# A change to a kernel

A Trainium2 kernel in Tile. Each change is traced through the code before it is run; then its result is given, and at the end why.

## The inputs

From the reference program:

~~~python
D_MODEL = 1024
BATCH = 1
SEQ = 1024
DEPTH = 1
DEC_BATCH = 8
DEC_SEQ = 16
PAST_LEN = 512
CHUNK = 64
BAND_CHUNKS = 8
WINDOW = BAND_CHUNKS * CHUNK
ATT_HEADS = 16
ATT_HEAD_DIM = 64
ATT_WIDTH = ATT_HEADS * ATT_HEAD_DIM
MAX_REL = 256
SSD_WIDTH = 2 * D_MODEL
SSD_HEAD_DIM = 64
SSD_HEADS = SSD_WIDTH // SSD_HEAD_DIM
SSD_GROUPS = 4
SSD_STATE = 128
CONV_WIDTH = 4
CONV_CH = SSD_WIDTH + 2 * SSD_GROUPS * SSD_STATE
N_BRANCH = 2
EPS = 1e-6
IN_SIZES = (ATT_WIDTH, ATT_WIDTH, ATT_WIDTH, ATT_WIDTH, SSD_WIDTH, CONV_CH, SSD_HEADS, N_BRANCH * D_MODEL)
IN_DIM = sum(IN_SIZES)
IN_SPLITS = tuple(int(v) for v in np.cumsum(IN_SIZES)[:-1])
kernel_name = "hybrid_chunkband_ssd_streaming_step"
_drawn_inputs = setup_inputs
def setup_inputs(seed: int = 0) -> dict:
    key = jax.random.key(seed)
    ks = jax.random.split(key, 32)
    f32 = jnp.float32
    rows = min(WINDOW, PAST_LEN)
    nrm = lambda k, shp, sc: jax.random.normal(k, shp, f32) * sc
    dt0 = jnp.exp(jax.random.uniform(ks[20], (DEPTH, SSD_HEADS), f32, np.log(1e-3), np.log(1e-1)))
    return {
        "x_prompt": nrm(ks[0], (BATCH, SEQ, D_MODEL), 1.0),
        "x_sample": nrm(ks[1], (DEC_BATCH, DEC_SEQ, D_MODEL), 1.0),
        "c_prompt": nrm(ks[2], (BATCH, D_MODEL), 1.0),
        "c_sample": nrm(ks[3], (DEC_BATCH, D_MODEL), 1.0),
        "cache_k": nrm(ks[4], (DEPTH, DEC_BATCH, rows, ATT_HEADS, ATT_HEAD_DIM), 1.0),
        "cache_v": nrm(ks[5], (DEPTH, DEC_BATCH, rows, ATT_HEADS, ATT_HEAD_DIM), 1.0),
        "state_conv": nrm(ks[6], (DEPTH, DEC_BATCH, CONV_WIDTH - 1, CONV_CH), 1.0),
        "state_ssm": nrm(ks[7], (DEPTH, DEC_BATCH, SSD_HEADS, SSD_HEAD_DIM, SSD_STATE), 0.5),
        "norm_g": 1.0 + nrm(ks[8], (DEPTH, D_MODEL), 0.02),
        "w_ada": nrm(ks[9], (DEPTH, D_MODEL, 3 * D_MODEL), 0.5 * D_MODEL ** -0.5),
        "b_ada": nrm(ks[10], (DEPTH, 3 * D_MODEL), 0.01),
        "w_in": nrm(ks[11], (DEPTH, D_MODEL, IN_DIM), D_MODEL ** -0.5),
        "q_norm_g": 1.0 + nrm(ks[12], (DEPTH, ATT_HEAD_DIM), 0.02),
        "k_norm_g": 1.0 + nrm(ks[13], (DEPTH, ATT_HEAD_DIM), 0.02),
        "rel_bias": nrm(ks[14], (DEPTH, ATT_HEADS, 2 * MAX_REL + 1), 0.1),
        "w_att_proj": nrm(ks[15], (DEPTH, ATT_WIDTH, D_MODEL), ATT_WIDTH ** -0.5),
        "conv_w": nrm(ks[16], (DEPTH, CONV_WIDTH, CONV_CH), CONV_WIDTH ** -0.5),
        "conv_b": nrm(ks[17], (DEPTH, CONV_CH), 0.01),
        "dt_bias": dt0 + jnp.log(-jnp.expm1(-dt0)),
        "a_log": jnp.log(jax.random.uniform(ks[18], (DEPTH, SSD_HEADS), f32, 1.0, 16.0)),
        "d_skip": 1.0 + nrm(ks[19], (DEPTH, SSD_HEADS), 0.1),
        "ssd_norm_g": 1.0 + nrm(ks[21], (DEPTH, SSD_WIDTH), 0.02),
        "w_ssd_proj": nrm(ks[22], (DEPTH, SSD_WIDTH, D_MODEL), SSD_WIDTH ** -0.5),
        "w_out": nrm(ks[23], (DEPTH, D_MODEL, D_MODEL), D_MODEL ** -0.5),
    }
def setup_inputs(seed=0):
    import zlib
    import numpy as np
    out = dict(_drawn_inputs(seed))
    spreads = {}
    factors = {'cache_k': 8.0,
     'cache_v': 7.56,
     'q_norm_g': 8.0,
     'k_norm_g': 2.81,
     'rel_bias': 8.0,
     'conv_b': 3.789,
     'd_skip': 4.985,
     'ssd_norm_g': 8.0}
    for name, (base, spread) in spreads.items():
        noise = np.random.default_rng([zlib.crc32(name.encode()), seed]).standard_normal(out[name].shape)
        drawn = base * np.exp(spread * noise) if base else spread * noise
        out[name] = __import__('jax').numpy.asarray(drawn.astype(out[name].dtype))
    for name, factor in factors.items():
        out[name] = (out[name] * factor).astype(out[name].dtype)
    return out
~~~

## The kernel

This version passes the check below. Parts that the changes do not touch are left out, as marked.

~~~python
from contextlib import ExitStack
import concourse.bass as bass
import concourse.tile as tile
from concourse import mybir
from concourse._compat import with_exitstack
F32 = mybir.dt.float32
F32R = mybir.dt.float32r
U16 = mybir.dt.uint16
F16 = mybir.dt.float16
AF = mybir.ActivationFunctionType
ALU = mybir.AluOpType
P = 128
D = 1024
KT = D // P
NP = 1024
NB = 8
NS = 16
NT = NP + NB * NS
G3 = NT // 3
NH = 16
HD = 64
NU = NH // 2
NPAIR = 16
NG = 4
PPG = NPAIR // NG
NCV = 24
HALO = 3
RW = HALO + NP + NB * (HALO + NS)
EPS = 1e-6
AHEAD = 2
GATED = (0, 1, 2, 5, 6, 9, 10, 11, 13, 14)
BIG = -1e30
TURN = 9000
COLS = 53184
QCOLS = 1024
VCOLS = 6 * 1024
RCOLS = 16 * NT + 4 * 1024 + 1280 + 32
FCOLS = COLS - RCOLS - QCOLS - VCOLS
NQ = 3 * P
NQL = NQ + 32
C_ID, C_U, C_UB, C_ONE, C_BLK, C_BM, C_SEL, C_S4, C_BM4 = 0, 128, 256, 384, 512, 640, 648, 680, 712
NCONST = 716
PARAMS = [("norm_g", KT), ("b_ada", 24), ("conv_w", NCV * 4), ("conv_b", NCV), ("qk_g", 2), ("dskip", NPAIR),
          ("ssd_g", NPAIR), ("dt_bias", 32), ("a_log", 32)]
NPAR = sum(w for _, w in PARAMS)
class NoSlot(Exception):
    pass
class Arena:
    def __init__(self, base, cols):
        self.base = base
        self.cols = cols
        self.live = {}
        self.freed = []
        self.tags = {}
        self.clock = 0
        self.now = [0.0]
    def set_layout(self, start, spec):
        slots = {}
        at = start
        for tag, n, size in spec:
            slots[tag] = []
            for _ in range(n):
                slots[tag].append((at, size))
                at += size
        assert at <= self.cols, at
        return slots
    def alloc(self, slots, tag, cols, cold=None):
        best = None
        for at, size in slots[tag]:
            assert cols <= size, (tag, cols, size)
            if any(a < at + size and at < a + s for a, s in self.live.items()):
                continue
            age = 0
            warm = False
            for a, s, t, x, w in self.freed:
                if a < at + size and at < a + s:
                    age = max(age, t)
                    warm = warm or x == cold and self.now[0] < w + 25000
            if warm:
                continue
            if best is None or age < best[0]:
                best = (age, at, size)
        if best is None:
            raise NoSlot(f"{tag}: {sorted(self.live.items())}")
        _, at, size = best
        self.live[at] = size
        self.tags[at] = tag
        return at
    def release(self, at):
        size = self.live.pop(at)
        self.clock += 1
        self.freed = [x for x in self.freed if not (at <= x[0] and x[0] + x[1] <= at + size)]
        self.freed.append((at, size, self.clock, self.tags[at], self.now[0]))
class Buf:
    def __init__(self, arena, at, cols):
        self.arena, self.at, self.cols = arena, at, cols
        v = arena.base[:, at:at + cols]
        if v.dtype == F32R:
            self.r, self.ap = v, v.bitcast(F32)
        else:
            self.ap = v
    def free(self):
        self.arena.release(self.at)
@with_exitstack
def trunk_kernel(ctx: ExitStack, tc: tile.TileContext, h):
    nc = tc.nc
    sb = ctx.enter_context(tc.tile_pool(name="sb", bufs=1))
    psd = ctx.enter_context(tc.tile_pool(name="psd", bufs=3, space=bass.MemoryType.PSUM))
    psg = ctx.enter_context(tc.tile_pool(name="psg", bufs=3, space=bass.MemoryType.PSUM))
    pss = ctx.enter_context(tc.tile_pool(name="pss", bufs=1, space=bass.MemoryType.PSUM))
    drp = ctx.enter_context(tc.tile_pool(name="drp", bufs=1, space=bass.MemoryType.DRAM))
    base = sb.tile([P, FCOLS], F32, name="arena")
    arena = Arena(base, FCOLS)
    rbase = sb.tile([P, RCOLS], F32R, name="rarena")
    rarena = Arena(rbase, RCOLS)
    class Part:
        def __init__(self, name, cols, side):
            self.name, self.cols, self.side = name, cols, side
            self.arena, self.pool = Arena(None, cols), None
        def phase(self, name, dtype):
            assert not self.arena.live
            self.close()
            with tc.using_default_side(self.side):
                self.pool = tc.tile_pool(name=f"{self.name}_{name}", bufs=1)
                self.arena.base = self.pool.__enter__().tile([P, self.cols], dtype, name=f"{self.name}a_{name}")
        def close(self):
            if self.pool is not None:
                self.pool.__exit__(None, None, None)
# ... lines 129 to 134 left out
    def nm(s):
        uid[0] += 1
        return f"{s}{uid[0]}"
    def pg(cols=512):
        return psg.tile([P, 512], F32, tag="g", name=nm("g"))[:, :cols]
    fixed = [0]
    def fix(cols):
        a = fixed[0]
        fixed[0] += cols
        return base[:, a:a + cols]
    cst = fix(NCONST)
    cpar = fix(NPAR)
    par, at = {}, 0
# ... lines 148 to 150 left out
    sel_r = rbase[:, RCOLS - 32:]
    silc = fix(KT * 32)
    modt = fix(24 * 9)
    amod = fix(KT * 9)
    cwh, cbh = par["conv_w"], par["conv_b"]
    nega = fix(32)
# ... lines 157 to 171 left out
    XW = 3 * 288 + 2 * 256
    L_RAW = arena.set_layout(fixed[0], [("raw", 2, 1024)])
    L_ATT = arena.set_layout(Z0, [("Q", 1, 16 * P), ("T", 5, NT), ("S", 10, 640), ("U", 2, 640), ("K", 4, 512), ("q", 1, 256), ("d", 1, 256),
                                  ("k", 1, 128), ("p", 1, 128), ("n", 2, 36 + 3 * 16), ("t", 6, 14)])
    L_ATT["Z"] = L_ATT["T"][2:]
    L_SSD = arena.set_layout(Z0, [("X", 1, XW), ("R", 2, 1184), ("t", 8, 36), ("pad", 1, 576), ("T", 9, NT), ("Y", 1, 1184), ("H", 1, 1024),
                                  ("g", 3, G3)])
    L_HEAD = dict(L_SSD, T=[x for x in L_SSD["T"] if x[0] + x[1] <= Z0 + 7 * NT])
    L_START = arena.set_layout(Z0, [("T", 11, NT), ("ada", 5, 1024), ("e", 2, 256)])
    L_TAIL = arena.set_layout(Z0, [("T", 15, NT)])
    L_SM = arena.set_layout(Z0 + 15 * NT, [("e", 2, 384)])
    L_H = rarena.set_layout(H0, [("h", 16, NT)])
    L_W = rarena.set_layout(W0, [("w", 4, 1024)])
    L_WA = rarena.set_layout(W0, [("w", 2, 1024)])
    L_QR = rarena.set_layout(W0 + 2 * 1024, [("q", 3, 1024)])
    L_Q = qarena.set_layout(0, [("q", 1, 1024)])
    L_ST = rarena.set_layout(W0 + 4 * 1024, [("b", 4, P), ("s", 2, P), ("x", 2, 2 * P)])
    L_W3 = varena.set_layout(0, [("w", 2, 3 * 1024)])
    L_W7 = varena.set_layout(0, [("w", 2, 7 * NQL)])
    L_QS = qarena.set_layout(0, [("ada", 1, 1024)])
    L_VA = varena.set_layout(0, [("ada", 6, 1024)])
    L_VT = varena.set_layout(0, [("T", 5, 1184)])
    v_open = [False]
    def alloc(lay, tag, cols, cold=None):
        if lay is L_Q:
            try:
                return alloc(L_QR, tag, cols)
            except NoSlot:
                pass
        if lay is L_SSD and tag == "H":
            try:
                return Buf(qarena, qarena.alloc(L_QS, "ada", cols), cols)
            except NoSlot:
                pass
        if lay is L_Q or lay is L_QS:
            return Buf(qarena, qarena.alloc(lay, tag, cols), cols)
        if lay is L_W3 or lay is L_W7 or lay is L_VT or lay is L_VA:
            return Buf(varena, varena.alloc(lay, tag, cols), cols)
        if lay is L_H or lay is L_W or lay is L_WA or lay is L_QR or lay is L_ST:
            return Buf(rarena, rarena.alloc(lay, tag, cols, cold), cols)
        if (lay is L_SSD or lay is L_HEAD or lay is L_TAIL) and tag == "T" or lay is L_HEAD and tag == "Y":
            if v_open[0]:
                try:
                    return alloc(L_VT, "T", cols)
                except NoSlot:
                    pass
        return Buf(arena, arena.alloc(lay, tag, cols), cols)
# ... lines 219 to 221 left out
    def walloc(lay, tag, cols):
        while True:
            try:
                return alloc(lay, tag, cols)
            except NoSlot as x:
                blocked[0] = str(x)
                yield None
# ... lines 229 to 250 left out
    late = tc.keep_in_program_order
    att_d = drp.tile([NU, P, NT], F32, name="att_d")
    y_d = drp.tile([NPAIR, P, NT], F32, name="y_d")
    acs_d = drp.tile([32, NT], F32, name="acs_d")
    eacs_d = drp.tile([32, NT], F32, name="eacs_d")
    gate_d = drp.tile([16, P, NT], F32, name="gate_d")
    def rsqrt_small(v):
        late(nc.gpsimd.memset(v[2], -0.5))
        nc.gpsimd.tensor_tensor(v[1], v[0], v[2], ALU.pow)
        for _ in range(2):
            nc.gpsimd.tensor_tensor(v[2], v[1], v[1], ALU.mult)
            nc.gpsimd.tensor_tensor(v[2], v[2], v[0], ALU.mult)
            nc.gpsimd.tensor_scalar(v[2], v[2], -0.5, 1.5, ALU.mult, ALU.add)
            nc.gpsimd.tensor_tensor(v[1], v[1], v[2], ALU.mult)
    jobs, parts = [], []
    wraw, wsplit = {}, {}
    loaded = [0]
    hold = [False]
    def job(*raw):
        jobs.append([len(parts) + i for i in range(len(raw))])
        parts.extend(raw)
    def w_ahead():
        while not hold[0] and loaded[0] < len(parts) and len(wraw) < 2:
            b = alloc(L_RAW, "raw", 1024)
            x = parts[loaded[0]]
            dma(b.ap[:, :x.shape[1]], x)
            wraw[loaded[0]] = b
            loaded[0] += 1
# ... lines 279 to 298 left out
        wsplit[i][2] = j + 1
        w_ahead()
    def w_split_last(i, keep):
        n = NQL
        if i not in wsplit:
            hi = alloc(L_W7, "w", 7 * n)
            wsplit[i] = [hi, alloc(L_W7, "w", 7 * n), 0]
        hi, lo, j = wsplit[i]
        if j == 3:
            row = alloc(L_WA, "w", 1024)
            wsplit[i].append(row)
        w_ahead()
        b = wraw.pop(jobs[i][j])
        pieces = [(hi.r, hi.ap, lo.r, 2 * j * n, 0, 2 * n if j < 3 else n)]
        if j == 3:
            pieces.append((row.r, row.ap, row.r[:, n:], 0, n, n))
        for h_, f_, l_, o, r, w in pieces:
            keep(nc.scalar.activation(h_[:, o:o + w], b.ap[:, r:r + w], AF.Copy))
            keep(nc.vector.tensor_tensor(l_[:, o:o + w], b.ap[:, r:r + w], f_[:, o:o + w], ALU.subtract))
        b.free()
        wsplit[i][2] = j + 1
        w_ahead()
    def w_left(i):
        return i < len(jobs) and (i not in wsplit or wsplit[i][2] < len(jobs[i]))
    def get_w(i):
        while w_left(i):
            w_split(i)
        return wsplit[i][:2]
    def w_wait(i):
        while w_left(i):
            try:
                w_split(i)
            except NoSlot as x:
                blocked[0] = str(x)
                yield None
        return wsplit[i][:2]
    def w_next(i, keep=lambda x: x):
        if w_left(i + 1):
            try:
                w_split(i + 1, keep, "q")
            except NoSlot:
                pass
    def w_done(i):
        hi, lo = wsplit.pop(i)[:2]
        if i not in handed:
            hi.free()
            lo.free()
    handed = set()
    def w_over(i, k):
        c = {3: slice(0, 512), 5: slice(512, 768), 7: slice(768, 1024)}[k]
        if k == 3:
            w_next(i)
            if i + 1 >= len(jobs) or i + 1 in wsplit or len(jobs[i]) > 1 or len(jobs[i + 1]) > 1 or jobs[i + 1][0] not in wraw:
                return
            handed.add(i)
            wsplit[i + 1] = wsplit[i][:2] + [1]
        elif i not in handed:
            return
        hi, lo, _ = wsplit[i + 1]
        b = wraw[jobs[i + 1][0]]
        nc.scalar.activation(hi.r[:, c], b.ap[:, c], AF.Copy)
        nc.vector.tensor_tensor(lo.r[:, c], b.ap[:, c], hi.ap[:, c], ALU.subtract)
        if k == 7:
            wraw.pop(jobs[i + 1][0]).free()
            w_ahead()
    widx = [0]
    att_left = [2 * NU]
    job(h["wall"][0])
    for u in range(NU - 1):
        job(*(h["wall"][1 + 4 * u + i] for i in range(3)))
        job(h["wall"][4 + 4 * u])
    job(*(h["wlast"][i] for i in range(4)))
    jobs_att = [len(jobs)]
    for x in [h["wall"][i] for i in range(29, 85)] + [h["watt"][i] for i in range(8)] + [h["wssd"][i] for i in range(16)] \
            + [h["wout"][i] for i in range(8)]:
        job(x)
    def dense(ops, evict, nk=KT, outs=1, last=False, wide=False, order=(0, 1, 2), other=False):
        i = widx[0]
        widx[0] += 1
        hi, lo = yield from w_wait(i)
        if len(jobs[min(i + 1, len(jobs) - 1)]) > 3:
            w_next(i)
        def mm(ps, o, g, k, parts=(0, 1)):
            tok = slice(g * G3, (g + 1) * G3)
            wc = slice((k * outs + o) * P, (k * outs + o + 1) * P)
            kh, kl = ops[k]
            if 0 in parts:
                nc.tensor.matmul(ps, hi.r[:, wc], kh.r[:, tok], start=k == 0, stop=False)
                nc.tensor.matmul(ps, hi.r[:, wc], kl.r[:, tok], start=False, stop=False)
            if 1 in parts:
                nc.tensor.matmul(ps, lo.r[:, wc], kh.r[:, tok], start=False, stop=k == nk - 1)
        for o in range(outs):
            if wide or (last and o == outs - 1):
                if wide or other:
                    acc = [pg(G3) for _ in range(3)]
                else:
                    acc = [psd.tile([P, G3], F32, tag="d", name=nm("d")) for _ in range(3)]
                for k in range(nk):
                    while len(ops) <= k:
                        blocked[0] = "operand"
                        yield None
                    for g in range(3):
                        mm(acc[g], o, g, k)
                        if k == nk - 1:
                            yield from evict(o, g, slice(g * G3, (g + 1) * G3), acc[g]) or ()
                        yield 3 * 162.5
                    if last and o == outs - 1:
                        for x in ops[k]:
                            x.free()
                    if k == 2 and o == 0:
                        w_next(i)
                continue
            for g in order:
                ps = psd.tile([P, G3], F32, tag="d", name=nm("d"))
                for k in range(nk):
                    while len(ops) <= k:
                        blocked[0] = "operand"
                        yield None
                    mm(ps, o, g, k)
                    if nk == KT and g == order[-1] and k in (3, 5, 7):
                        w_over(i, k)
                    yield 3 * 162.5
                yield from evict(o, g, slice(g * G3, (g + 1) * G3), ps) or ()
                if o == 0 and (g == 0 or len(jobs[min(i + 1, len(jobs) - 1)]) > 1):
                    w_next(i)
        w_done(i)
    def dense_tok(evict):
        i = widx[0]
        widx[0] += 1
        hi, lo = yield from w_wait(i)
        n = NQ if len(jobs[i]) == 3 else NQL
        for t in range(9):
            ps = pg(n) if i == 1 and t == 2 else psd.tile([P, n], F32, tag="d", name=nm("d"))
            tok = slice(t * P, (t + 1) * P)
            ks = [7, 0, 1, 2, 3, 4, 5, 6] if n == NQL and t == 8 else range(KT)
            for j, k in enumerate(ks):
                if n == NQL and k == 7:
                    row = wsplit[i][3]
                    wh, wl = row.r[:, :n], row.r[:, n:2 * n]
                else:
                    wh, wl = hi.r[:, k * n:(k + 1) * n], lo.r[:, k * n:(k + 1) * n]
                kh, kl = hops[k]
                nc.tensor.matmul(ps, kh.r[:, tok], wh, start=j == 0, stop=False)
                nc.tensor.matmul(ps, kh.r[:, tok], wl, start=False, stop=False)
                nc.tensor.matmul(ps, kl.r[:, tok], wh, start=False, stop=j == KT - 1)
                yield 3 * 173.0 * n / NQ
                if n == NQL and t == 8 and k == 7:
                    row.free()
                    w_next(i, late)
            yield from evict(t, ps)
            if t in (2, 4, 6):
                w_next(i, late)
        w_done(i)
    ct_ = alloc(L_START, "e", 256)
    dma(ct_.ap, h["cT"])
    xs_in = []
    for k in range(KT):
        b = alloc(L_START, "T", NT)
        dma(b.ap, h["xT"][k])
        xs_in.append(b)
    dma(cst, h["const"])
    dma(cpar, h["par"])
    wada = []
    def ada_load(k):
        ws = [alloc(L_VA if 2 < k < 6 else L_QS if (k, i) == (2, 1) else L_START, "ada", 1024) for i in range(2)]
        for i, w in enumerate(ws):
            dma(w.ap, h["wada1"][k][:, i * 1024:(i + 1) * 1024])
        wada.append(ws)
    ada_load(0)
    w01 = [alloc(L_W, "w", 1024) for _ in range(2)]
    wsplit[0] = w01 + [1]
    hold[0] = True
    wraw[0] = alloc(L_RAW, "raw", 1024)
    dma(wraw[0].ap, parts[0])
    loaded[0] = 1
    for k in range(1, 6):
        ada_load(k)
    nc.vector.memset(eps1, EPS)
    late(nc.scalar.activation(silc, ct_.ap, AF.Tanh, scale=0.5))
    late(nc.scalar.activation(eps2, eps1, AF.Sqrt))
    late(nc.vector.scalar_tensor_tensor(silc, silc, 1.0, ct_.ap, ALU.add, ALU.mult))
    ct_.free()
    late(nc.vector.tensor_scalar(silc, silc, 0.5, None, ALU.mult))
    hhi = [alloc(L_H, "h", NT) for _ in range(KT)]
    hlo = [alloc(L_H, "h", NT) for _ in range(KT)]
    hops = list(zip(hhi, hlo))
    m3 = modt.rearrange("p (j b) -> p j b", b=9)
    a3 = amod.rearrange("p (j b) -> p j b", b=9)
    s3 = silc.rearrange("p (j b) -> p j b", b=32)
    groups = [slice(g * G3, (g + 1) * G3) for g in range(3)]
    NO = 48
    acc = alloc(L_START, "T", NT)
    sq = [alloc(L_START, "T", NT) for _ in range(2)]
    pa = pg(9 * NO)
    pf = pg()
    late(nc.scalar.activation(acc.ap, xs_in[0].ap, AF.Square))
    FILL = {3: ((True, 384, (0, 1, 2, 3, 4, 5)),),
            4: ((False, 512, (0, 1, 2, 3)),),
            5: ((True, 512, (4, 4, 4, 5)),),
            6: ((True, 288, (0, 1, 2, 3, 4, 5)),),
            7: ((False, 384, (0, 1, 2, 3)), (False, 256, (4, 5, 4, 5)), (True, 384, (6, 7, 6, 7)))}
    fill = [alloc(L_W, "w", 1024), alloc(L_RAW, "raw", 1024)]
    f32r, f16 = fill[0].r, fill[1].ap.bitcast(F16)[:, :1024]
    late(nc.gpsimd.tensor_copy(f16, xs_in[0].ap[:, :1024]))
    late(nc.vector.tensor_copy(f32r, xs_in[0].ap[:, :1024]))
    for k in range(1, KT):
        s_ = sq[k % 2]
        for tok in groups if k == KT - 1 else (slice(0, NT),):
            late(nc.scalar.activation(s_.ap[:, tok], xs_in[k].ap[:, tok], AF.Square))
            late(nc.vector.tensor_tensor(acc.ap[:, tok], acc.ap[:, tok], s_.ap[:, tok], ALU.add))
        x = xs_in[k].ap
        if k == 2:
            late(nc.tensor.matmul(pf, x[:, :P], x[:, :512], start=True, stop=True))
        if k > 2:
            late(nc.tensor.matmul(pf[:, :64], x[:, :P], x[:, :64], start=True, stop=True))
            for half, n, where in FILL[k]:
                y = f16 if half else f32r
                for w in where:
                    late(nc.tensor.matmul(pf[:, :n], y[:, w * P:w * P + P], y[:, w * 64:w * 64 + n], start=True, stop=True))
    for j in range(9):
        late(nc.tensor.matmul(pa[:, j * NO:(j + 1) * NO], acc.ap[:, j * P:(j + 1) * P], ones[:, :NO], start=True, stop=True))
    pa = pa.rearrange("p (j c) -> p j c", c=NO)[:, :, 0]
    def mod_cols(ps, w, width, late=late):
        for k in range(KT):
            j = k % 4
            c, o = divmod(k, KT // len(w))
            o *= width
            late(nc.tensor.matmul(ps[32 * j:32 * j + 32, :], s3[:, k, :], w[c].ap[:, o:o + width], start=k < 4, stop=k >= 4,
                                  tile_position=(0, 32 * j)))
    def mod_sum(p2, me, js, late=late):
        for i, j in enumerate(js):
            late(nc.tensor.matmul(p2[:, 9 * i:9 * i + 9], me[:, i * P:(i + 1) * P], sel4, start=True, stop=True))
    def mod_bias(p2, js, late=late):
        for i, j in enumerate(js):
            late(nc.vector.tensor_scalar(m3[:, j, :], p2[:, 9 * i:9 * i + 9], par["b_ada"][:, j:j + 1], None, ALU.add))
    ms, mp, p2s = {}, {}, {}
    def mod_a(k, copy=True):
        w = wada[k]
        ps = mp[k] = pg(256)
        ms[k] = alloc(L_START, "e", 256)
        mod_cols(ps, w, 256)
        for x in w:
            x.free()
        if copy:
            mod_copy(k)
    def mod_copy(k):
        late(nc.scalar.activation(ms[k].ap, mp.pop(k), AF.Copy))
    def mod_b(k):
        p2 = p2s[k] = pg(18)
        me = ms.pop(k)
        mod_sum(p2, me.ap, (k, 8 + k))
        me.free()
    def mod_c(k):
        p2 = p2s.pop(k)
        late(nc.scalar.activation(m3[:, k, :], p2[:, :9], AF.Identity, bias=par["b_ada"][:, k:k + 1]))
        late(nc.scalar.activation(a3[:, k, :], p2[:, 9:18], AF.Identity, scale=par["norm_g"][:, k:k + 1],
                                  bias=par["b_ada"][:, 8 + k:9 + k]))
    def samples(x):
        return x.ap[:, NP:].rearrange("p (b q) -> p b q", q=NS)
    def norm_x(k):
        x = xs_in[k]
        late(nc.vector.tensor_tensor(x.ap, x.ap, rbc.ap, ALU.mult))
    ht = {}
    def h_samples(k):
        x, t = xs_in[k], alloc(L_START, "T", NT)
        ht[k] = t
        ts_ = samples(t)
        late(nc.vector.tensor_tensor(ts_, samples(x), a3[:, k, 1:].unsqueeze(2).to_broadcast([P, NB, NS]), ALU.mult))
        late(nc.vector.tensor_tensor(ts_, ts_, m3[:, k, 1:].unsqueeze(2).to_broadcast([P, NB, NS]), ALU.add))
    def h_hi(k, c):
        late(nc.scalar.activation(hhi[k].r[:, c], xs_in[k].ap[:, c], AF.Identity, scale=a3[:, k, 0:1], bias=m3[:, k, 0:1]))
    def h_rest(k):
        x, t = xs_in[k], ht[k]
        late(nc.scalar.activation(t.ap[:, :NP], x.ap[:, :NP], AF.Identity, scale=a3[:, k, 0:1], bias=m3[:, k, 0:1]))
        x.free()
    def h_smp(k):
        late(nc.scalar.activation(hhi[k].r[:, NP:], ht[k].ap[:, NP:], AF.Copy))
    def h_low(k):
        late(nc.vector.tensor_tensor(hlo[k].r, ht[k].ap, hhi[k].ap, ALU.subtract))
    first = []
    def z_mm(k, wpart, hop, gs=(0, 1, 2)):
        for g in gs:
            late(nc.tensor.matmul(first[g], w01[wpart].r[:, k * P:(k + 1) * P], hop[k].r[:, groups[g]],
                                  start=k == 0 and wpart == 0 and hop is hhi, stop=k == KT - 1 and hop is hlo))
    v = [sq[1].ap[:, i * 9:(i + 1) * 9] for i in range(4)]
    def w01_high(c):
        late(nc.scalar.activation(w01[0].r[:, c], wraw[0].ap[:, c], AF.Copy))
    def w01_low(c):
        late(nc.vector.tensor_tensor(w01[1].r[:, c], wraw[0].ap[:, c], w01[0].ap[:, c], ALU.subtract))
    late(nc.scalar.activation(v[3], pa, AF.Sqrt, scale=1.0 / D, bias=eps1))
    late(nc.vector.tensor_scalar(v[0], pa, 1.0 / D, EPS, ALU.mult, ALU.add))
    late(nc.vector.reciprocal(v[1], v[3]))
    late(nc.vector.tensor_tensor(v[2], v[1], v[1], ALU.mult))
    late(nc.vector.scalar_tensor_tensor(v[2], v[2], -0.5, v[0], ALU.mult, ALU.mult))
    late(nc.vector.scalar_tensor_tensor(v[1], v[2], 1.5, v[1], ALU.add, ALU.mult))
    late(nc.vector.scalar_tensor_tensor(par["b_ada"][:, 8:16], par["b_ada"][:, 8:16], 1.0, par["norm_g"], ALU.add, ALU.mult))
    mod_a(0)
    w01_high(slice(0, 1024))
    rbc = sq[0]
    x = xs_in[0]
    rp = [psd.tile([P, G3], F32, tag="d", name=nm("d")) for _ in range(3)]
    for g, tok in enumerate(groups):
        for j in range(3):
            late(nc.tensor.matmul(rp[g][:, j * P:(j + 1) * P], v[1][:, 3 * g + j:3 * g + j + 1].to_broadcast([P, P]), ident,
                                  start=True, stop=True))
        late(nc.vector.tensor_tensor(x.ap[:, tok], x.ap[:, tok], rp[g], ALU.mult))
        if g == 0:
            mod_b(0)
            mod_c(0)
            w01_low(slice(0, 256))
        h_hi(0, slice(tok.start, min(tok.stop, NP)))
        late(nc.scalar.activation(rbc.ap[:, tok], rp[g], AF.Copy))
    acc.free()
    sq[1].free()
    for x_ in fill:
        x_.free()
    h_samples(0)
    norm_x(1)
    h_smp(0)
    sp = pss.tile([P, 2, 512], F32, tag="s", name=nm("s"))
    first.extend([sp[:, 0, :G3], sp[:, 1, :G3], psd.tile([P, G3], F32, tag="d", name=nm("d"))])
    def w_high(j):
        late(nc.scalar.activation(wsplit[1][0].r[:, j * 1024:(j + 1) * 1024], wraw[1 + j].ap, AF.Copy))
    def w_low2(j):
        hi, lo, _ = wsplit[1]
        b = wraw.pop(1 + j)
        c = slice(j * 1024, (j + 1) * 1024)
        late(nc.vector.tensor_tensor(lo.r[:, c], b.ap, hi.ap[:, c], ALU.subtract))
        b.free()
    for k in range(KT):
        if k == 0:
            z_mm(0, 0, hhi, (0,))
            mod_a(1)
            z_mm(0, 0, hhi, (1,))
            z_mm(0, 1, hhi, (0, 1))
            z_mm(0, 0, hhi, (2,))
            z_mm(0, 1, hhi, (2,))
            mod_b(1)
            h_rest(0)
            mod_c(1)
            mod_a(2, False)
            mod_a(3, False)
            h_low(0)
            h_samples(1)
            h_hi(1, slice(0, NP))
            h_smp(1)
            mod_copy(2)
            h_rest(1)
            w01_low(slice(256, 1024))
            wraw.pop(0).free()
            z_mm(0, 0, hlo)
            mod_b(2)
            mod_c(2)
            norm_x(2)
            for i in range(3):
                if i == 1:
                    ada_load(6)
                    ada_load(7)
                b = wraw[1 + i] = alloc(L_RAW, "raw", 1024) if i < 2 else alloc(L_START, "T", 1024)
                dma(b.ap, parts[1 + i])
            loaded[0] = 4
            hold[0] = False
        else:
            if k + 1 < KT:
                h_samples(k + 1)
                h_hi(k + 1, slice(0, NP))
            if k + 2 < KT:
                mod_copy(k + 2)
            if 2 < k < 6:
                w_high(k - 3)
            if k + 1 < KT:
                h_smp(k + 1)
                h_rest(k + 1)
            h_low(k)
            z_mm(k, 0, hhi)
            z_mm(k, 1, hhi)
            if k + 3 < KT:
                mod_a(k + 3, False)
            if k + 2 < KT:
                mod_b(k + 2)
                mod_c(k + 2)
                norm_x(k + 2)
            if 2 < k < 6:
                w_low2(k - 3)
            z_mm(k, 0, hlo)
        ht.pop(k).free()
        if k == 2:
            v_phase("att", F32R)
            wsplit[1] = [alloc(L_W3, "w", 3 * 1024) for _ in range(2)] + [3]
    rbc.free()
    late(nc.scalar.activation(sel_r, sel, AF.Copy))
    late(nc.vector.tensor_scalar(par["qk_g"][:, 0:1], par["qk_g"][:, 0:1], HD ** -0.5, None, ALU.mult))
    late(nc.vector.tensor_scalar(cwh, cwh, 0.5, None, ALU.mult))
    late(nc.vector.tensor_scalar(cbh, cbh, 0.5, None, ALU.mult))
    q_phase("att", F32R)
    widx[0] = 1
    get_w(1)
    turn = alloc(L_ATT, "T", NT)
    z_first = alloc(L_ATT, "T", NT)
    turn.free()
    def ev_z(z, keep=lambda x: x):
        def ev(o, g, tok, ps):
            keep(nc.scalar.activation(z.ap[:, tok], ps, AF.Tanh, scale=0.5))
            keep(nc.vector.scalar_tensor_tensor(z.ap[:, tok], z.ap[:, tok], 1.0, ps, ALU.add, ALU.mult))
        return ev
    w_done(0)
    clock = rarena.now
    credit = [0.0]
    urgent, paced = [], []
    def ready(cond):
        while not cond():
            yield -1.0
    def until(t):
        while clock[0] < t:
            yield -1.0
    def pause(t):
        yield from until(clock[0] + t)
    def stored(*bufs):
        def wait():
            yield from pause(9000)
            for b in bufs:
                b.free()
        urgent.append(wait())
    def step(lst):
        for g in list(lst):
            try:
                c = next(g)
            except StopIteration:
                lst.remove(g)
                return True
            if c is not None and c >= 0:
                clock[0] += c
                credit[0] -= c
                return True
        return False
    def run(items):
        idle = 0
# ... lines 736 to 762 left out
    def token_sums(w32, rows, s, dst):
        ps = pg(G3)
        for g in range(3):
            nc.tensor.matmul(ps[32 * g:32 * g + 32, :], w32, s.ap[:, g * G3:(g + 1) * G3], start=True, stop=True,
                             tile_position=(0, 32 * g))
        nc.scalar.activation(s.ap[:96, :G3], ps[:96, :], AF.Copy)
        yield 1280
        for g in range(3):
            dma(dst[:, g * G3:(g + 1) * G3], s.ap[32 * g:32 * g + rows, :G3])
        s.free()
    def rsqrt_dram(d0, d1, nrow, width, b):
        n = nrow * 9
        v = [b.ap[:, i * n:(i + 1) * n] for i in range(3)]
        yield from pause(2300)
        dma(v[0], d0.rearrange("a b -> (a b)").rearrange("(p j) -> p j", p=P))
        nc.gpsimd.tensor_scalar(v[0], v[0], 1.0 / width, EPS, ALU.mult, ALU.add)
        rsqrt_small(v)
        yield from pause(6500 + 220 * n)
        dma(d1.rearrange("a b -> (a b)").rearrange("(p j) -> p j", p=P), v[1])
        b.free()
        yield from pause(2300)
    def planes(x, at, n):
        return x.ap[:, at:at + n * P].bitcast(U16).rearrange("p (t k) -> p t k", t=2)
    def words(x, at, n):
        return x.ap[:, at:at + n * P].bitcast(U16).rearrange("p (k t) -> p t k", t=2)
# ... lines 788 to 792 left out
    def ev_first():
        yield from pause(9500)
        for g in (2, 0, 1):
            yield from pause(2500)
            ev_z(z_first, late)(0, g, groups[g], first[g])
    urgent.append(ev_first())
    zs = {0: z_first}
    def attention(u):
# ... lines 801 to 803 left out
        def dense_gen():
# ... lines 805 to 810 left out
            def ev(t, ps):
# ... lines 812 to 819 left out
                if u == NU - 1:
                    nc.scalar.activation(dts["raw"].ap[:, t * 32:(t + 1) * 32], ps[:, NQ:], AF.Copy)
                nc.vector.tensor_reduce(nb.ap[:, 4 * t:4 * t + 4], s.ap.rearrange("p (h d) -> p h d", d=HD), mybir.AxisListType.X, ALU.add)
                s.free()
                st["n"] = t + 1
# ... lines 825 to 832 left out
        def prelude():
            bias = []
            for i, (t0, n) in enumerate(((0, 4), (4, 4), (8, 1))):
# ... lines 836 to 840 left out
                v = [ss] + [nb.ap[:, 36 + j * 16:36 + j * 16 + w] for j in range(2)]
                nc.gpsimd.tensor_scalar(ss, ss, 1.0 / HD, EPS, ALU.mult, ALU.add)
                rsqrt_small(v)
                o0 = 2 * (t0 % 8) * P
                x = qk.ap[:, o0:o0 + 2 * n * P].rearrange("p (h d) -> p h d", d=HD)
                nc.gpsimd.tensor_tensor(x, x, v[1].unsqueeze(2).to_broadcast([P, w, HD]), ALU.mult)
                yield from pause(2600 + 190 * w + 640 * n)
                if i == 0:
# ... lines 849 to 872 left out
                else:
# ... lines 874 to 881 left out
                    for e in range(2):
                        hs = slice(HD * e, HD * e + HD)
                        nc.scalar.activation(q4[hs, :, e, :], ps[hs, :P].rearrange("p (b s) -> p b s", s=NS), AF.Copy,
                                             scale=par["qk_g"][hs, 0:1])
# ... lines 886 to 898 left out
        def done():
            st["left"] -= 1
            att_left[0] -= 1
            if st["left"] == 0:
                dma(att_d[u], st["z"].ap)
                for n in ("z", "v"):
                    st[n].free()
        def exps(ps, sm_):
            n = len(ps)
            for e, p in enumerate(ps):
                nc.scalar.activation(p, p, AF.Exp, bias=sm_[:, 4 + e:5 + e], scale=-1.0, accum_out=sm_[:, 6 + e:7 + e])
            nc.vector.reciprocal(sm_[:, 8:8 + n], sm_[:, 6:6 + n])
            for e, p in enumerate(ps):
                nc.vector.tensor_scalar(p, p, sm_[:, 8 + e:9 + e], None, ALU.mult)
        def negated(p, least, ps, bap, most=3.0e38):
            late(nc.vector.tensor_tensor_reduce(p, ps, bap, -1.0, most, ALU.add, ALU.min, least))
        def prompt():
# ... lines 916 to 949 left out
            def weigh(js, po):
                cost = 200
                for a, j in enumerate(js):
                    n = min(j, 4) + 1
                    for i in range(n):
                        for e in range(2):
                            vc = (j + 1 - n + i) * P + e * HD
                            x, o = turned[j][e]
                            late(nc.tensor.matmul(po[e * HD:e * HD + HD, a * P:(a + 1) * P], v.ap[:, vc:vc + HD],
                                                  x.ap[:, o + i * P:o + (i + 1) * P], start=i == 0, stop=i == n - 1))
                    cost += 2 * n * 103
# ... lines 961 to 965 left out
            ROUNDS = (
# ... lines 967 to 973 left out
            for pieces, js in ROUNDS:
# ... lines 975 to 987 left out
                if pieces:
                    ps = pss.tile([P, 2, 512], F32, tag="s", name=nm("s"))
                    banks = [[ps[:, e, :] for e in range(2)], [pg() for _ in range(2)]]
                for m, c, w, k, o in pieces:
                    qs = slice(m * P, m * P + P)
                    kk = slice(max(m - 4, 0) * P + c, max(m - 4, 0) * P + c + w)
                    for i, (x, y) in enumerate(((qh, kh), (qh, kl), (ql, kh))):
                        for e in range(2):
                            hs = slice(HD * e, HD * e + HD)
                            late(nc.tensor.matmul(banks[k][e][:, o:o + w], x.r[hs, qs], y.r[hs, kk], start=i == 0, stop=i == 2))
                    cost += 3 * (max(w, 240) / 2.27 + 10)
# ... lines 999 to 1026 left out
        def sample():
# ... lines 1028 to 1032 left out
            for bg in range(2):
# ... lines 1034 to 1044 left out
                ps = pss.tile([P, 2, 512], F32, tag="s", name=nm("s"))
# ... lines 1046 to 1094 left out
                for e in range(2):
                    hs = slice(e * HD, (e + 1) * HD)
                    c = slice(NP + 64 * bg, NP + 64 * bg + 64)
                    nc.vector.scalar_tensor_tensor(
# ... lines 1099 to 1113 left out
        def ev(o, g, tok, ps):
            if g < 2:
                nc.scalar.activation(r.ap[:, HALO + g * G3:HALO + (g + 1) * G3], ps, AF.Copy)
            else:
                n = NP - 2 * G3
                nc.scalar.activation(r.ap[:, HALO + 2 * G3:HALO + NP], ps[:, :n], AF.Copy)
                nc.scalar.activation(rs[:, :, HALO:], ps[:, n:].rearrange("p (b c) -> p b c", c=NS), AF.Copy)
# ... lines 1121 to 1212 left out
    def gate_dense(**how):
        i = ngate[0]
        ngate[0] += 1
        def ev(o, g, tok, ps):
            t = yield from walloc(L_SSD, "g", G3)
            nc.scalar.activation(t.ap, ps, AF.Tanh, scale=0.5)
            store(gate_d[i][:, tok], t.ap)
            stored(t)
        yield from dense(hops, ev, **how)
    grp = {}
    def group_dense(g, lay):
        res = grp[g] = {"b": [], "c": [], "sq": None, "st": None}
        yield from conv_gen(16 + g, lay, res["b"])
        yield from conv_gen(20 + g, lay, res["c"])
    def group_lat(g):
# ... lines 1228 to 1253 left out
        res["ct"], res["tok"], res["cbm"] = ct, tok, cbm
    ssd_all = [True] + [False] * NPAIR
    def ssd(p):
        st = {}
# ... lines 1258 to 1275 left out
            def evz(o, g_, tok, ps):
                nc.scalar.activation(z.ap[:, tok], ps, AF.Tanh, scale=0.5)
                nc.vector.scalar_tensor_tensor(z.ap[:, tok], z.ap[:, tok], 1.0, ps, ALU.add, ALU.mult)
# ... lines 1279 to 1284 left out
        def prelude():
# ... lines 1286 to 1294 left out
            for e in range(2):
                dma(eb.ap[e * HD:(e + 1) * HD], eacs_d[hds[e]:hds[e] + 1].to_broadcast([HD, NT]))
            h0 = yield from walloc(lay, "H", NP)
            dma(h0.ap, h["h0"][p])
# ... lines 1299 to 1311 left out
        def main():
# ... lines 1313 to 1328 left out
            yield from pause(1800)
            v4 = lambda t: t.rearrange("p (c e d) -> p c e d", e=2, d=HD)
            for dst, sc in ((xd, d4), (xw, w4)):
                f = sc[:, :, 2 * p:2 * p + 2].unsqueeze(3).to_broadcast([P, 9, 2, HD])
                nc.vector.tensor_tensor(v4(dst.ap), v4(xw.ap), f, ALU.mult)
                yield from pause(1300)
# ... lines 1335 to 1356 left out
            def masked(q):
                t = alloc(L_ST, "x", 2 * P)
                i = 2 * (q % 2)
                nc.gpsimd.tensor_tensor(t.r.rearrange("p (b n) -> p b n", n=P), xs[q // 2].ap.unsqueeze(1).to_broadcast([P, 2, P]),
                                        bmask4[:, i:i + 2].unsqueeze(2).to_broadcast([P, 2, P]), ALU.mult)
                return t
            xm = [masked(0), masked(1)]
            yield from pause(1500)
            for j in range(2):
# ... lines 1366 to 1370 left out
                for s in range(4):
# ... lines 1372 to 1375 left out
                    for e in range(2):
                        o = c * P + e * HD
                        nc.vector.scalar_tensor_tensor(
                            hst.ap[:, o:o + HD], hst.ap[:, o - P:o - P + HD], e4[:, c, 2 * p + e:2 * p + e + 1],
                            ps[:, s * P + e * HD:s * P + e * HD + HD], ALU.mult, ALU.add)
                yield 4 * 213
                yield from pause(900)
# ... lines 1383 to 1385 left out
            sp = pss.tile([P, 2, 512], F32, tag="s", name=nm("s"))
            py = []
            for j in range(3):
                n = min(4, 9 - 4 * j)
                ps = sp[:, j, :] if j < 2 else pg()
                for s in range(n):
                    c = 4 * j + s
                    cs = slice(c * P, (c + 1) * P)
                    for e in range(2):
                        he = slice(e * HD, (e + 1) * HD)
                        nc.tensor.matmul(ps[he, s * P:(s + 1) * P], xd.ap[:, c * P + e * HD:c * P + e * HD + HD], me[e].ap[:, cs],
                                         start=True, stop=True)
                py.append(ps)
            for b in range(NB):
                for e in range(2):
                    he = slice(e * HD, (e + 1) * HD)
                    o = b * P + e * HD
                    late(nc.tensor.matmul(py[2][he, P + b * NS:P + (b + 1) * NS], h0.ap[:, o:o + HD],
                                          ct.ap[:, NP + b * NS:NP + (b + 1) * NS], start=True, stop=True))
            yield 3500
# ... lines 1406 to 1425 left out
            stored(hst)
            h4 = h0.ap.rearrange("p (b e d) -> p b e d", e=2, d=HD)
            nc.vector.scalar_tensor_tensor(x.ap, x.ap, 0.5, z.ap, ALU.mult, ALU.mult)
            yield from pause(800)
            nc.vector.tensor_tensor(h4, h4, s4[:, :, 2 * p:2 * p + 2].unsqueeze(3).to_broadcast([P, NB, 2, HD]), ALU.mult)
            yield from pause(1800)
            store(y_d[p], x.ap)
# ... lines 1433 to 1459 left out
            if p % PPG == PPG - 1:
# ... lines 1461 to 1464 left out
                r0 = drp.tile([1, NT], F32, name=nm("ya"))
                r1 = res["r"] = drp.tile([1, NT], F32, name=nm("yb"))
# ... lines 1467 to 1472 left out
    def gates_dense():
        n = 16 - len(GATED)
        for i in range(n):
            yield from gate_dense(last=i == n - 1)
    def split(t, ops):
        hi = yield from walloc(L_H, "h", NT)
        lo = yield from walloc(L_H, "h", NT)
        nc.scalar.activation(hi.r, t.ap, AF.Copy)
        yield from pause(900)
        nc.vector.tensor_tensor(lo.r, t.ap, hi.ap, ALU.subtract)
        t.free()
        ops.append((hi, lo))
    att_ops, out_ops = [], []
    ssd_ops = [[] for _ in range(NG)]
    def att_prep():
        yield from ready(lambda: ssd_all[NPAIR])
        for u in range(NU):
            t = yield from walloc(L_TAIL, "T", NT)
            dma(t.ap, att_d[u])
            yield from pause(3000)
            urgent.append(split(t, att_ops))
    def gate_loads():
        yield from ready(lambda: len(att_ops) >= NU - 1)
        for i in range(16):
            t = yield from walloc(L_TAIL, "T", NT)
            dma(t.ap, gate_d[i])
            gates.append(t)
            yield from pause(5000 if i < 2 else 10500)
# ... lines 1501 to 1517 left out
    def att_dense():
        for c in range(8):
            def ev(o, g, tok, ps, c=c):
                while len(gates) <= c:
                    blocked[0] = "gates"
                    yield None
                x = gates[c].ap[:, tok]
                nc.vector.scalar_tensor_tensor(x, x, 1.0, ps, ALU.add, ALU.mult)
            yield from dense(att_ops, ev, last=c == 7, wide=c == 0, other=True)
    def ssd_dense(g):
        for cp in range(4):
            def ev(o, g_, tok, ps, cp=cp):
                c = 2 * cp + o
                t = alloc(L_SM, "e", G3)
                nc.vector.scalar_tensor_tensor(t.ap, gates[8 + c].ap[:, tok], 1.0, ps, ALU.add, ALU.mult)
                nc.vector.tensor_tensor(gates[c].ap[:, tok], gates[c].ap[:, tok], t.ap, ALU.add)
                t.free()
                if g == NG - 1 and g_ == 2:
                    gates[8 + c].free()
                    urgent.append(split(gates[c], out_ops))
# ... lines 1538 to 1588 left out
    def head_dense():
        yield from group_dense(0, L_HEAD)
# ... lines 1591 to 1603 left out
def kernel(**inputs):
# ... lines 1605 to 1609 left out
    def lay(a):
        return np.ascontiguousarray(a)
    def kblock(w, c0, n):
        kt = w.shape[0] // P
        return w[:, c0:c0 + n].reshape(kt, P, n).transpose(1, 0, 2).reshape(P, kt * n)
    def cmaj(v):
        return v.reshape(-1, P).T
    ar = {}
    x = np.concatenate([f["x_prompt"].reshape(NP, D), f["x_sample"].reshape(NB * NS, D)], 0)
    ar["xT"] = lay(x.T.reshape(KT, P, NT))
    c = np.concatenate([f["c_prompt"], f["c_sample"]], 0)
    cp = np.zeros((P, KT, 32), f32)
    cp[:, :, :9] = c.T.reshape(KT, P, 9).transpose(1, 0, 2)
    ar["cT"] = cp.reshape(P, KT * 32)
    wa = f["w_ada"][0]
    ar["wada1"] = lay(np.stack([
        np.concatenate([wa[:, k * P:(k + 1) * P], wa[:, D + k * P:D + (k + 1) * P]], 1)
        .reshape(KT, P, 256).transpose(1, 0, 2).reshape(P, 2048) for k in range(KT)]))
    ar["wada2"] = lay(np.concatenate([kblock(wa, 2 * D + i * 512, 512).reshape(P, 4, 1024).transpose(1, 0, 2) for i in range(2)], 0))
    ar["b_ada"] = lay(cmaj(f["b_ada"][0]))
# ... lines 1630 to 1659 left out
    ar["qk_g"] = lay(np.stack([np.tile(f["q_norm_g"][0], 2), np.tile(f["k_norm_g"][0], 2)], 1))
# ... lines 1661 to 1685 left out
    ar["sconv"] = lay(sc.transpose(2, 3, 0, 1).reshape(NCV, P, NB * HALO))
    ar["dskip"] = lay(np.repeat(f["d_skip"][0], HD).reshape(NPAIR, P).T)
    ar["ssd_g"] = lay(cmaj(f["ssd_norm_g"][0]))
    ar["dt_bias"] = lay(np.tile(f["dt_bias"][0][None], (P, 1)))
    ar["a_log"] = lay(np.tile(f["a_log"][0][None], (P, 1)))
# ... lines 1691 to 1696 left out
    same = (i[:, None] // NS) == (i[None, :] // NS)
# ... lines 1698 to 1700 left out
    const[:, C_BM:C_BM + NB] = (i[:, None] // NS) == np.arange(NB)[None, :]
    const[:, C_SEL:C_SEL + 2] = (i[:, None] // HD) == np.arange(2)[None, :]
    const[:, C_S4:C_S4 + 32] = (i[:, None] % 32) == np.arange(32)[None, :]
    const[:, C_BM4:C_BM4 + 4] = (i[:, None] // NS) % 4 == np.arange(4)[None, :]
    ar["const"] = const
    ar["par"] = lay(np.concatenate([ar.pop(n) for n, _ in PARAMS], 1))
    nc = bacc.Bacc("TRN2", target_bir_lowering=False, num_devices=1)
    h, arrays = {}, {}
    for n, a in ar.items():
        arrays[f"in_{n}_dram"] = a
        h[n] = nc.dram_tensor(f"in_{n}_dram", a.shape, mybir.dt.from_np(a.dtype), kind="ExternalInput").ap()
    outs = {"out_y": (KT, P, NT), "out_k": (NU, P, 640), "out_v": (NU, P, 640), "out_conv": (NCV, P, 9 * HALO),
            "out_hp": (NPAIR, P, P), "out_hs": (NPAIR, P, NB * P)}
    for n, s in outs.items():
        h[n] = nc.dram_tensor(f"{n}_dram", s, F32, kind="ExternalOutput").ap()
# ... lines 1716 to 1722 left out
    for n in ("out_k", "out_v"):
# ... lines 1724 to 1726 left out
        t = t.reshape(D, 640)
        kv.append((lay(t[:, :512].T).reshape(1, 1, 512, NH, HD), lay(t[:, 512:].T).reshape(1, NB, NS, NH, HD)))
    co = r["out_conv_dram"].reshape(NCV, P, 9, HALO).transpose(2, 3, 0, 1).reshape(9, HALO, NCV * P)
    hp = r["out_hp_dram"].transpose(0, 2, 1)
    hs = r["out_hs_dram"].reshape(NPAIR, P, NB, P).transpose(2, 0, 3, 1)
    return (yp, ys, kv[0][0], kv[1][0], lay(co[:1]).reshape(1, 1, HALO, NCV * P), lay(hp).reshape(1, 1, 32, HD, P),
            kv[0][1], kv[1][1], lay(co[1:]).reshape(1, NB, HALO, NCV * P), lay(hs).reshape(1, NB, 32, HD, P))
~~~

## The check

Each version is built for the chip and then run in the instruction-level simulator with its race detector on. The run must end, and the outputs must be finite and agree with the reference within bounds. A version can fail by a data race, a semaphore race, a deadlock, NaN or inf, wrong values, a read of memory that it has not written, or a refusal by the build. The simulator fills memory that was never written with NaN and refuses most reads of bytes that still belong to an earlier tile. Tile gives a tile its slot at its first write; tiles of one tag take their slots in the order in which the code first writes them, while other ready work may be reordered; a deadlock over slots is found when the kernel is built.

## Change 1, to the kernel above

~~~diff
--- before.py
+++ after.py
@@ -496,7 +496,7 @@
             4: ((False, 512, (0, 1, 2, 3)),),
             5: ((True, 512, (4, 4, 4, 5)),),
             6: ((True, 288, (0, 1, 2, 3, 4, 5)),),
-            7: ((False, 384, (0, 1, 2, 3)), (False, 256, (4, 5, 4, 5)), (True, 384, (6, 7, 6, 7)))}
+            7: ((False, 256, (0, 1, 2, 3)), (True, 128, (0, 1, 2, 3, 4, 5)))}
     fill = [alloc(L_W, "w", 1024), alloc(L_RAW, "raw", 1024)]
     f32r, f16 = fill[0].r, fill[1].ap.bitcast(F16)[:, :1024]
     late(nc.gpsimd.tensor_copy(f16, xs_in[0].ap[:, :1024]))
@@ -515,6 +515,15 @@
                 y = f16 if half else f32r
                 for w in where:
                     late(nc.tensor.matmul(pf[:, :n], y[:, w * P:w * P + P], y[:, w * 64:w * 64 + n], start=True, stop=True))
+            if k == KT - 1:
+                for w in range(4):
+                    for e in range(2):
+                        late(nc.tensor.matmul(pf[e * HD:e * HD + HD, :P], f16[:, w * P + e * HD:w * P + e * HD + HD], f16[:, w * P:w * P + P],
+                                              start=True, stop=True))
+                for w in range(3):
+                    for e in range(2):
+                        late(nc.tensor.matmul(pf[:, :320], f16[e * HD:e * HD + HD, w * P:w * P + P], f16[e * HD:e * HD + HD, w * P:w * P + 320],
+                                              start=True, stop=True))
     for j in range(9):
         late(nc.tensor.matmul(pa[:, j * NO:(j + 1) * NO], acc.ap[:, j * P:(j + 1) * P], ones[:, :NO], start=True, stop=True))
     pa = pa.rearrange("p (j c) -> p j c", c=NO)[:, :, 0]
~~~

### Trace

1. The diff, in order.
- Hunk 1: `FILL[7]` becomes `(False, 256, (0..3))` and `(True, 128, (0..5))`. It reads `f32r` and `f16` and writes `pf[:, :n]`.
- Hunk 2, first loop (k = 7): 8 matmuls into `pf[e*64:e*64+64, :128]`, operands from `f16` on all 128 partitions.
- Hunk 2, second loop: 6 matmuls into `pf[:, :320]`, both operands from `f16[e*64:e*64+64, ...]`.
- No new tile, tag or semaphore. `pf = pg()` is one [128, 512] fp32 tile of tag "g", which is 2 KiB per partition, one bank.

2. Who writes the operands? `late(nc.gpsimd.tensor_copy(f16, xs_in[0].ap[:, :1024]))` and `late(nc.vector.tensor_copy(f32r, xs_in[0].ap[:, :1024]))` write columns 0..1023 on all 128 partitions before the `k` loop. Both buffers are released only at `for x_ in fill: x_.free()`, after the loop. Every new read is traced between the write and the release.

3. Hunk 1 bounds.
- `f32r`, n = 256: w = 0 reads 0..127 and 0..255; w = 3 reads 384..511 and 192..447.
- `f16`, n = 128: w = 0 reads 0..127 twice; w = 5 reads 640..767 and 320..447.
- All lie under 1024, and the outputs of 256 and 128 columns fit the bank.
- The removed entries are matmuls into `pf` on the same two operands, which the remaining ones still read, so no wait on another engine's write disappears.

4. Does any value depend on `pf`? In the printed lines it appears only as a matmul output with `start=True, stop=True`. The sums hold 128 or 64 products of unit-normal values, accumulated in fp32, so they are finite. The cast of x to fp16 is far inside range. Nothing here reaches an output.

5. First new loop by hand.
- w = 0, e = 0: stationary columns 0..63, moving 0..127, output partitions 0..63.
- w = 0, e = 1: stationary 64..127, output partitions 64..127.
- w = 3, e = 1: stationary 448..511, moving 384..511.
- K = 128, M = 64, N = 128. The output start partitions 0 and 64 are legal column positions, and both operands start at partition 0.
- Can the pair collide in the bank? These are column tiles on disjoint partitions: quadrants 0-1 against 2-3. The Trainium skill ("PSUM — Partial Sum Buffer") states that different column tiles may use one bank at the same time on disjoint partitions. The pair is safe.

6. Second new loop by hand.
- w = 0, e = 0: stationary `f16[0:64, 0:128]`, moving `f16[0:64, 0:320]`, output `pf[0:128, 0:320]`.
- w = 0, e = 1: the same columns on partitions 64..127, the same output.
- w = 1: columns 128..255 and 128..447. w = 2: 256..383 and 256..575.
- K = 64, M = 128, N = 320. Reads are in bounds, 1280 bytes fit the bank, and both operands share the start partition 0 or 64, a legal row position.

7. Do e = 0 and e = 1 run together in one bank?
- The row tile follows the operands' start partition, so e = 0 is row position 0 and e = 1 is row position 64. They are neighbours on TensorE.
- The Trainium skill ("TensorE: Matmul & The Clock Gate") states that matmuls start and end in program order but overlap when they sit in different row groups, starting a few ns apart. Each streams 320 columns, at least 133 ns.
- Both write all four quadrants of the `pf` bank, the same 1280 bytes per partition.
- The PSUM page states that different row tiles cannot access one bank at once, that software must synchronise them, and that such writes raised error 1004 at four or more fp32 columns.
- What orders them? `late` is `tc.keep_in_program_order`, which fixes issue order. Tile gives two TensorE instructions on one bank queue order only, and that does not suffice across row tiles. No other engine's access to `pf` lies between them to bring in a semaphore.
- The pair is therefore an unsynchronised bank conflict. It recurs at each of the five alternations, including (w = 0, e = 1) to (w = 1, e = 0).

8. Contrast with the kernel's own row-tiled matmuls. In `prompt`, `late(nc.tensor.matmul(banks[k][e][:, o:o + w], x.r[hs, qs], y.r[hs, kk], ...))` sends each `e` to `ps[:, e, :]` or to its own `pg()`, a separate bank per row tile. The new loop has no `e` in its output index.

9. Remaining places. The following matmuls write `pa`, another live "g" tile and so another bank. The count of `pg()` calls is unchanged, and so is the order in which their tiles are first written; `pf` is merely released 12 matmuls later, and those matmuls wait on no slot. The lines of `run`, `prelude` and `kernel` are partly left out and are not guessed at.

10. Weighing. Bounds, initialisation, values and slots close in steps 2 to 6 and 9. One fault stands: the row tiles at partitions 0 and 64 write `pf[:, :320]` back to back with queue order alone, on every schedule, first at w = 0. That `pf` is never read does not remove the collision. The version is expected to fail there as a PSUM bank conflict; a build-time refusal of the same pair is the less likely form.

Verdict before the run: it fails with a data race (chance of passing: 14 in 100).

### Result

The version failed with a data race.

~~~text
PsumBankConflict: PSUM bank conflict (core 0): PE WRITE(g2_114) and the earlier PE WRITE(g2_114) both use PSUM bank 3, partitions 0-31, and nothing orders them: the earlier instruction is PE instruction #76 and engine PE is only synchronized with PE instructions through #0. PSUM collision: two Tensor Engine matmuls from different row tiles (stationary operands at SBUF partitions 0 and 64, tiling mode 64x128) write the same PSUM bank quadrant (partitions 0-127 and 0-127) without ordering. The PE array runs different row tiles of one tiling mode concurrently; on trn2 this is NRT error 1004 (PSUM_COLLISION) at 4 or more fp32 columns per matmul and silently wrong sums at 1-2 columns.
Prior Instruction I-180 :  PE Matmult out=[dt.float32@g2_114_set:[[512, 128], [1, 320]]] in=[dt.float16@arena_69_set+5184:[[44352, 64], [1, 320]], dt.float16@arena_69_set+5184:[[44352, 64], [1, 128]]] start_tensor_calc=True stop_tensor_calc=True tile_size=(64, 128) tile_position=(0, 0) ldweights=False 
Current Instruction I-181 :  PE Matmult out=[dt.float32@g2_114_set:[[512, 128], [1, 320]]] in=[dt.float16@arena_69_set+2843712:[[44352, 64], [1, 320]], dt.float16@arena_69_set+2843712:[[44352, 64], [1, 128]]] start_tensor_calc=True stop_tensor_calc=True tile_size=(64, 128) tile_position=(64, 0) ldweights=False 
~~~

## Trying a fix

Step 7 already found this fault: instructions I-180 and I-181 are the pair (w = 0, e = 0) and (w = 0, e = 1), row tiles 0 and 64 in mode 64x128, both writing `g2_114`, which is `pf`, in bank 3. A repair has to give each row tile its own bank, as `banks[k][e]` does in `prompt`.

~~~diff
--- before.py
+++ after.py
@@ -521,7 +521,8 @@
                         late(nc.tensor.matmul(pf[e * HD:e * HD + HD, :P], f16[:, w * P + e * HD:w * P + e * HD + HD], f16[:, w * P:w * P + P],
                                               start=True, stop=True))
+                pfe = [pf, pg()]
                 for w in range(3):
                     for e in range(2):
-                        late(nc.tensor.matmul(pf[:, :320], f16[e * HD:e * HD + HD, w * P:w * P + P], f16[e * HD:e * HD + HD, w * P:w * P + 320],
+                        late(nc.tensor.matmul(pfe[e][:, :320], f16[e * HD:e * HD + HD, w * P:w * P + P], f16[e * HD:e * HD + HD, w * P:w * P + 320],
                                               start=True, stop=True))
     for j in range(9):
~~~

Row tile 0 now writes only `pf` and row tile 64 only the new tile, so the two live banks never meet. The tag "g" has three slots and holds exactly `pf`, the new tile and `pa`. `mod_a(0)` then reuses a released slot. The risk is that reuse: a 128-row matmul may follow row tile 64 into its bank, but in another tiling mode, while the message speaks of one mode. That leaves a moderate doubt. Chance of passing: 84 in 100.

The patched version passed the check.

The run confirms that with `pfe = [pf, pg()]` the check finds no conflict left; the patched version was not run on a chip. The patch cures the fault: all six matmuls still run, and the two row tiles can still overlap, each in its own bank. The try said that a repair has to give each row tile its own bank, which is too strict: the message asks for ordering, so a real wait between the two row tiles would also do, at the price of their overlap. It gives up only the shared output and takes the third "g" slot for that stretch. No printed place shows the same slip.

## Why change 1 failed

The rule stands in the message and in the Trainium skill, "PSUM — Partial Sum Buffer", which agree: different row tiles of one tiling mode may not write one bank quadrant together unsynchronised. By that rule a trn2 chip would report error 1004 although no printed line reads `pf` (not run on a chip). Before the change, every printed matmul into `pf` took its operands from all 128 partitions, so no second row tile existed there.

The trace in hindsight. The forecast was right. Step 7 decided it, and the message names its pair and its rule. The result settles step 10's doubt: the race detector reported it, the build did not refuse it. The patched version keeps the first new loop, consistent with step 5. The failing run stopped at the first pair, so it shows nothing of the other alternations of step 7. Step 4's claim that `pf` is never read rests on printed lines only, as it states; step 2 relies on printed writes. No second fault was named.

To carry over. When added matmuls of one tiling mode take operands from different start partitions (row tiles at 0 and 64) and follow one another on TensorE, check that each row tile writes its own PSUM bank, or that a wait or an explicit drain keeps their writes to one bank quadrant apart, even if the output is filler that nothing reads. Program order alone does not separate them.
